# A change to a kernel

A Trainium2 kernel in raw Bass. Each change is traced through the code before it is run; then its result is given, and at the end why.

## The inputs

From the reference program:

~~~python
D_MODEL = 1024
BATCH = 1
SEQ = 256
DEPTH = 2
CHUNK = 64
HEAD_DIM = 64
A_HEADS = 8
A_WIDTH = A_HEADS * HEAD_DIM
A_LEFT_CHUNKS = 8
A_BAND = (A_LEFT_CHUNKS + 1) * CHUNK
REL_CLIP = 256
POOL_WINDOWS = (2, 4, 8, 16)
POOL_GROUPS = 4
POOL_GROUP_DIM = 128
B_WIDTH = POOL_GROUPS * POOL_GROUP_DIM
C_HEADS = 4
C_QK_WIDTH = C_HEADS * 2 * HEAD_DIM
C_V_DIM = 2 * HEAD_DIM
C_WIDTH = C_HEADS * C_V_DIM
Q_BLOCK = 128
ROPE_THETA = 500000.0
ROPE_DIM = HEAD_DIM // 4
N_BRANCH = 3
IN_SIZES = [A_WIDTH] * 3 + [B_WIDTH] + [C_QK_WIDTH] * 2 + [C_WIDTH] + [D_MODEL] * N_BRANCH
D_IN = sum(IN_SIZES)
N_EXPERTS = 64
TOP_K = 8
N_GROUPS = 8
TOPK_GROUPS = 4
EXPERT_DIM = 256
ROUTED_SCALE = 2.5
DISPATCH_BLOCK = 128
DN_ALPHA = (2 * DEPTH) ** 0.25
DN_BETA = (8 * DEPTH) ** -0.25
LN_EPS = 1e-5
RMS_EPS = 1e-5
kernel_name = "hybrid_chunk_causal_moe_trunk"
_drawn_inputs = setup_inputs
def setup_inputs(seed: int = 0) -> dict:
    key = jax.random.key(seed)
    ks = jax.random.split(key, 24)
    L, D, E, F = DEPTH, D_MODEL, N_EXPERTS, EXPERT_DIM
    def nrm(k, shape, scale):
        return jax.random.normal(k, shape, jnp.float32) * scale
    return {
        "x": nrm(ks[0], (BATCH, SEQ, D), 1.0),
        "w_in": nrm(ks[1], (L, D, D_IN), D ** -0.5),
        "rel_bias": nrm(ks[2], (L, A_HEADS, 2 * REL_CLIP + 1), 0.2),
        "pool_w": nrm(ks[3], (L, POOL_GROUPS, POOL_GROUP_DIM, POOL_GROUP_DIM), POOL_GROUP_DIM ** -0.5),
        "pool_scale": 1.0 + nrm(ks[4], (L, B_WIDTH), 0.05),
        "lambda_q1": nrm(ks[5], (L, HEAD_DIM), 0.1),
        "lambda_k1": nrm(ks[6], (L, HEAD_DIM), 0.1),
        "lambda_q2": nrm(ks[7], (L, HEAD_DIM), 0.1),
        "lambda_k2": nrm(ks[8], (L, HEAD_DIM), 0.1),
        "subln_g": 1.0 + nrm(ks[9], (L, C_V_DIM), 0.05),
        "w_branch_a": nrm(ks[10], (L, A_WIDTH, D), A_WIDTH ** -0.5),
        "w_branch_b": nrm(ks[11], (L, B_WIDTH, D), B_WIDTH ** -0.5),
        "w_branch_c": nrm(ks[12], (L, C_WIDTH, D), C_WIDTH ** -0.5),
        "w_out": nrm(ks[13], (L, D, D), D ** -0.5 * DN_BETA),
        "ln1_g": 1.0 + nrm(ks[14], (L, D), 0.05),
        "ln1_b": nrm(ks[15], (L, D), 0.02),
        "router_w": nrm(ks[16], (L, D, E), D ** -0.5),
        "router_bias": nrm(ks[17], (L, E), 0.01),
        "expert_w_gate_up": nrm(ks[18], (L, E, D, 2 * F), D ** -0.5),
        "expert_w_down": nrm(ks[19], (L, E, F, D), F ** -0.5 * DN_BETA),
        "shared_w_gate_up": nrm(ks[20], (L, D, 2 * F), D ** -0.5),
        "shared_w_down": nrm(ks[21], (L, F, D), F ** -0.5 * DN_BETA),
        "ln2_g": 1.0 + nrm(ks[22], (L, D), 0.05),
        "ln2_b": nrm(ks[23], (L, D), 0.02),
    }
def setup_inputs(seed=0):
    import zlib
    import numpy as np
    out = dict(_drawn_inputs(seed))
    spreads = {}
    factors = {}
    for name, (base, spread) in spreads.items():
        noise = np.random.default_rng([zlib.crc32(name.encode()), seed]).standard_normal(out[name].shape)
        drawn = base * np.exp(spread * noise) if base else spread * noise
        out[name] = __import__('jax').numpy.asarray(drawn.astype(out[name].dtype))
    for name, factor in factors.items():
        out[name] = (out[name] * factor).astype(out[name].dtype)
    return out
~~~

## The kernel

This version passes the check below. Parts that the changes do not touch are left out, as marked.

~~~python
from contextlib import ExitStack
import concourse.bass as bass
from concourse import mybir
F32 = mybir.dt.float32
F32R = mybir.dt.float32r
BF16 = mybir.dt.bfloat16
I32 = mybir.dt.int32
ALU = mybir.AluOpType
ACT = mybir.ActivationFunctionType
AX = mybir.AxisListType.X
P = 128
D = 1024
KD = D // P
S = 256
TT = S // P
L = 2
CHUNK = 64
WIDTH = 512
KW = WIDTH // P
NE = 64
PAIRS = NE // 2
FE = 256
KF = FE // P
SLOTS = 64
ROUNDS = S // SLOTS
GROUPS = 8
TOPK_GROUPS = 4
ROUTED_SCALE = 2.5
ALPHA = (2 * L) ** 0.25
LN_EPS = 1e-5
RMS_EPS = 1e-5
REL_CLIP = 256
NEG = -1e30
POOL_WINDOWS = (2, 4, 8, 16)
ROPE_THETA = 500000.0
ROPE_DIM = 16
CONST = {}
CONST_COLS = 0
for _name, _width in (("ident", P), ("cos", S), ("sin", S), ("rotate", P), ("mask", S), ("iota", SLOTS),
                      ("earlier", GROUPS * GROUPS), ("ones", P), ("ramp", 4 * 16), ("before", P)):
    CONST[_name] = (CONST_COLS, CONST_COLS + _width)
    CONST_COLS += _width
Z_BLOCKS = [("qa", 0), ("ka", 512), ("va", 1024), ("qc", 2048), ("kc", 2560), ("vc", 3072), ("ub", 1536),
            ("ga", 3584), ("ga", 4096), ("gb", 4608), ("gb", 5120), ("gc", 5632), ("gc", 6144)]
BLOCKS = ([("z", b) for b in range(9)] + [("branch", 0)] + [("z", 9), ("z", 10), ("branch", 1)]
          + [("z", 11), ("z", 12), ("branch", 2), ("out", 0), ("out", 1), ("shared_up", 0), ("shared_down", 0)])
NB = len(BLOCKS)
WBUFS = 3
UNITS = 8
def unit(i):
    return i // 4, (i % 4) // 2, i % 2
def plan():
    sc = lambda i: [("scores", i, 0), ("scores", i, 1)]
    tr = lambda i: [("turn", i, j) for j in range(2 if unit(i)[0] == 0 else 1)]
    after = {
        4: sc(0), 5: sc(1), 6: tr(0) + sc(2), 7: [("pv", 0, 0)] + tr(1) + sc(3),
        8: [("pv", 1, 0)] + tr(2) + [("rope", 0, 0), ("rope", 0, 1)], 9: [("pv", 2, 0)] + tr(3),
        10: [("pv", 3, 0), ("rope", 1, 0), ("rope", 1, 1)], 11: sc(4), 12: sc(5), 13: tr(4) + sc(6),
# ... lines 59 to 64 left out
    for u in range(2 * len(Z_BLOCKS)):
        tasks.append(("z", u, 0))
        tasks += after.get(u, [])
    return tasks + [("xt", 1, g) for g in range(4)] + [("router", 0, 0), ("rank", 0, 0)]
PLAN = plan()
NT = len(PLAN)
INDEX = {task: n for n, task in enumerate(PLAN)}
RING = 4
CHUNKS = []
# ... lines 74 to 76 left out
NC = len(CHUNKS)
CHUNK_AT = {c: n for n, c in enumerate(CHUNKS)}
LAST_TASK = [("z", 2 * b + h, 0) if kind == "z" else ("branch", b, 2 * h + 1) for kind, b, h in CHUNKS]
AFTER_TASK = {task: n + WBUFS for n, task in enumerate(LAST_TASK) if n + WBUFS < NC}
def low_tasks():
    at = {}
    for task, n in AFTER_TASK.items():
        first = INDEX[task]
        last = first
        while last + 1 < NT and PLAN[last + 1][0] not in ("z", "branch"):
            last += 1
        inside = [PLAN[k] for k in range(first, last + 1) if PLAN[k][0] == "scores" and PLAN[k][2] == 1]
        at[inside[0] if inside else PLAN[last]] = n
    return at
LOW_AT = low_tasks()
assert len(LOW_AT) == len(AFTER_TASK)
BLOCK_OF_Z = {b: n for n, (kind, b) in enumerate(BLOCKS) if kind == "z"}
BLOCK_OF = {(kind, b): n for n, (kind, b) in enumerate(BLOCKS) if kind != "z"}
def build(nc, x, w_in, rel_bias, pool_w, pool_scale, lambda_q1, lambda_k1, lambda_q2, lambda_k2, subln_g,
# ... lines 96 to 98 left out
    with ExitStack() as ctx:
        def sb(name, shape, dt=F32):
            return ctx.enter_context(nc.sbuf_tensor(name, shape, dt))
        def sem(name):
            return ctx.enter_context(nc.semaphore(name))
# ... lines 104 to 109 left out
        subln_sb = sb("subln_sb", [P, L])
        router_sb = sb("router_sb", [P, KD, NE])
        rbias_sb = sb("rbias_sb", [P, L, NE])
        before_b = sb("before_b", [P, P], BF16)
        ones_b = sb("ones_b", [P, P], BF16)
        gate_s = sb("gate_s", [P, 1])
        eps = sb("eps", [P, 2])
        nlam = sb("nlam", [P, L])
        lam_sum = sb("lam_sum", [P, L, 2])
        neg_max = sb("neg_max", [P, 2, 4])
        sums = sb("sums", [P, 2, 4])
        recips = sb("recips", [P, 2, 4])
        stats = sb("stats", [P, 2, 6])
        mean_var = sb("mean_var", [P, TT, 2])
        std = sb("std", [P, TT])
        rstd = sb("rstd", [P, TT])
        sel_b = sb("sel_b", [P, TT, NE], BF16)
        group_s = sb("group_s", [P, TT, GROUPS])
        group_r = sb("group_r", [P, TT, GROUPS])
        wsum = sb("wsum", [P, TT])
        count_f = sb("count_f", [P, 1])
        count_i = sb("count_i", [P, L], I32)
        slot_of = sb("slot_of", [P, TT, ROUNDS * NE])
        gate_f = sb("gate_f", [P, TT, NE])
        gate_parts = sb("gate_parts", [P, TT, NE, 2], F32R)
        turn_pick = sb("turn_pick", [P, TT, P + 8], F32R)
        onehot = sb("onehot", [P, TT, 2 * P], F32R)
        onehot_t = sb("onehot_t", [P, S], F32R)
        hid = sb("hid", [P, FE])
        hid_t = sb("hid_t", [P, KF, P])
        def region(name, size):
            first = (nc.sbuf_base + 31) // 32 * 32
            sb(name, [P, size // 4])
            return lambda n, offset, shape, dt=F32: nc.alloc_sbuf_tensor_at(n, shape, dt, offset=first + offset)
        KB = 1024
        place = region("weights_region", 48 * KB)
        gu_a = place("gu_a", 0, [P, 2, KD, 2 * FE])
        dn_a = place("dn_a", 32 * KB, [P, 2, KF, D])
        w_hi = [place(f"w_hi{n}", 16 * n * KB, [P, KD, S], F32R) for n in range(WBUFS)]
        w_lo = [place(f"w_lo{n}", (16 * n + 8) * KB, [P, KD, S], F32R) for n in range(WBUFS)]
# ... lines 150 to 153 left out
        dn_c = place("dn_c", 0, [P, 2, KF, D])
        score = place("score", 8 * KB, [P, TT, NE])
        choice = place("choice", 8 * KB + 512, [P, TT, NE])
        replaced = place("replaced", 9 * KB, [P, TT, NE])
        sel = place("sel", 9 * KB + 512, [P, TT, NE])
        top = place("top", 10 * KB, [P, TT * GROUPS, 8])
        beats = place("beats", 10 * KB + 512, [P, TT, GROUPS, GROUPS])
        ties = place("ties", 11 * KB, [P, TT, GROUPS, GROUPS])
        sh_silu = place("sh_silu", 12 * KB, [P, KF, S])[:]
        sh_t = place("sh_t", 14 * KB, [P, KF, S])[:]
        arena_at = (nc.sbuf_base + 31) // 32 * 32
        arena = sb("arena", [P, 20480])
        def view(at, *shape, dt=F32):
            size = 1
            for n in shape:
                size *= n
            words = size if dt == F32 else size // 2
            v = arena[:, at:at + words]
            if dt != F32:
                v = v.bitcast(dt)
            if len(shape) == 2:
                v = v.rearrange("p (a b) -> p a b", a=shape[0])
            elif len(shape) == 3:
                v = v.rearrange("p (a b c) -> p a b c", a=shape[0], b=shape[1])
            return v
        gu_b = view(0, 2, KD, 2 * FE)
        dn_b = view(8192, 2, KF, D)
        xg_hi, xg_lo = [nc.alloc_sbuf_tensor_at(name, [P, TT, KD, P], F32R, offset=arena_at + 4 * at)
                        for name, at in (("xg_hi", 12288), ("xg_lo", 14336))]
        xe_t = view(16384, KD, 2 * P)
        y_hi = nc.alloc_sbuf_tensor_at("y_hi", [P, D], F32R, offset=arena_at + 4 * 18432)
        y_lo = nc.alloc_sbuf_tensor_at("y_lo", [P, D], F32R, offset=arena_at + 4 * 19456)
        gu = [gu_a[:], gu_b, ring_w[:].rearrange("p e (k n) -> p e k n", k=KD)]
        dn = [dn_a[:], dn_b, dn_c[:]]
        qa_t, ka_t, va = view(0, KW, S), view(1024, KW, S), view(2048, TT, WIDTH)
        qc_t, kc_t, vc = view(3072, KW, S), view(4096, KW, S), view(5120, TT, WIDTH)
        ub_t = view(6144, KW, S)
        probs = [view(7168, 4, S), view(8192, 4, S)]
        probs_t = view(9216, 4, 2, P)
        yc_t, mixed, pooled = view(11264, KW, S), view(12288, KW, S), view(13312, KW, S)
        bias_rev = view(14336, 8, S)
        yb_t = view(2048, KW, S)
        sig = view(0, KD, S)
        merged = view(18432, KD, S)
        squares, rms = view(7168, KW, S), view(8192, KW, S)
        lam_in = view(12288, L, 4, CHUNK)
        before_in = view(18432, 1, P)[:, 0, :]
        q_t, k_t = [qa_t, qc_t], [ka_t, kc_t]
        part_at = [(16384, 17408), (14336, 15360), (16384, 17408)]
        y_hi_of, y_lo_of = [[nc.alloc_sbuf_tensor_at(f"y{n}_{part}", [P, KW, S], F32R, offset=arena_at + 4 * at[i])
                             for n, at in zip("abc", part_at)] for i, part in enumerate(("hi", "lo"))]
        banks = [ctx.enter_context(nc.psum_tensor(f"bank{n}", [P, 512], F32)) for n in range(8)]
        acc = [[banks[2 * t + h] for h in range(2)] for t in range(TT)]
        bank_shared = acc[0]
        bank_gather, bank_even, bank_odd, bank_t = banks[4:8]
        def const(name):
            a, b = CONST[name]
            return cst[:, a:b]
        ident = const("ident")
        x_in = [sem(f"x_in{t}") for t in range(TT)]
        const_in = sem("const_in")
# ... lines 215 to 249 left out
        sel_ready = sem("sel_ready")
        count_ready = sem("count_ready")
        xg_hi_ready = sem("xg_hi_ready")
        xg_lo_ready = sem("xg_lo_ready")
# ... lines 254 to 259 left out
        gathered = sem("gathered")
        xe_ready = sem("xe_ready")
        up_done = sem("up_done")
        silu_ready = sem("silu_ready")
# ... lines 264 to 272 left out
        combined = sem("combined")
        acc_done = sem("acc_done")
        dve_step = sem("dve_step")
        loads_cleared = sem("loads_cleared")
        def at(l, task):
            n = l * NT + INDEX[task]
            return n, n % RING, n // RING
        def bank(l, task):
            return banks[4 + at(l, task)[1]]
        def wait_task(eng, l, task):
            eng.wait_ge(bank_ready, at(l, task)[0] + 1)
        def wait_evac(eng, l, task):
            _, b, uses = at(l, task)
            eng.wait_ge(bank_free[b], uses + 1)
        def free(ins, l, task):
            ins.then_inc(bank_free[at(l, task)[1]], 1)
        def more_rounds(eng, l):
            eng.wait_ge(count_ready, l + 1)
            most = eng.value_load(count_i[0:1, l:l + 1], min_val=0, max_val=S - 1)
            return eng.snap(most >> 6).with_bounds(min_val=0, max_val=ROUNDS - 1)
        def x_tile(t, j):
            return t[:, 4 * (j % 2):4 * (j % 2) + 4, P * (j // 2):P * (j // 2) + P]
        def chunk_in(n):
            kind, b, h = CHUNKS[n]
            if kind == "z":
                return ring_w[:, BLOCK_OF_Z[b] % 2, :].rearrange("p (k n) -> p k n", k=KD)[:, :, S * h:S * h + S]
            return ring_w[:, BLOCK_OF[kind, b] % 2, :].rearrange("p (k n) -> p k n", k=KW)[:, :, WIDTH * h:WIDTH * h + WIDTH]
        def chunk_part(buffers, n):
            part = buffers[n % WBUFS][:]
            return part if CHUNKS[n][0] == "z" else part.rearrange("p (k a) n -> p k (a n)", k=KW)
        HALVES = PAIRS // 2
        SIX, LONG = 6, 4
        SHORT_FROM = 2 + SIX * LONG
        IN_LONG = SHORT_FROM // 3 + 1
        assert SHORT_FROM % 3 == 2 and SHORT_FROM % 2 == 0 and SHORT_FROM < PAIRS
        def short_steps(more):
            return more * HALVES + (HALVES - SHORT_FROM // 2)
        def loads_before(l, shorts, slot):
            return l * (IN_LONG - 1) if slot == 2 else l * IN_LONG + shorts
        def norm_std(act, l, which, t):
            act.wait_ge(var_ready, TT * (2 * l + which) + t + 1)
            nc.scalar.activation(std[:, t:t + 1], mean_var[:, t, 1:2], ACT.Sqrt,
                                 bias=eps[:, 0:1]).then_inc(std_ready, 1)
        def load_ln(eng, l, which):
            g, b = ((ln1_g, ln1_b), (ln2_g, ln2_b))[which]
            eng.dma_start(ln_gb[:, 0, :], g[l].partition_broadcast(P)).then_inc(ln_in, 16)
            eng.dma_start(ln_gb[:, 1, :], b[l].partition_broadcast(P)).then_inc(ln_in, 16)
        def load_bias(eng, l):
            head = 2 * REL_CLIP + 1
            rows = bass.AP(tensor=rel_bias.tensor, offset=rel_bias.offset + l * 8 * head + REL_CLIP - P + 1,
                           ap=[[1, P], [head, 8], [1, S]])
            eng.dma_start(bias_rev, rows).then_inc(bias_in, 16)
        def load_params(eng, l):
            eng.dma_start(router_sb[:], router_w[l].rearrange("(p k) e -> p k e", k=KD)).then_inc(params_in, 16)
            eng.dma_start(pool_w_sb[:], pool_w[l].rearrange("g c d -> c g d")).then_inc(params_in, 16)
        block = ctx.enter_context(nc.Block())
        @block.sync
        def _(sp):
# ... lines 331 to 333 left out
            def load_block(l, n):
# ... lines 335 to 338 left out
                if bl >= 0:
                    if BLOCKS[before][0] in ("z", "branch"):
                        sp.wait_ge(w_lo_ready, NC * bl + CHUNK_AT[*BLOCKS[before], 1] + 1)
                    elif BLOCKS[before][0] == "shared_up":
                        sp.wait_ge(shared_up_done, 2 * (bl + 1))
                    elif BLOCKS[before][0] == "out":
                        sp.wait_ge(h_ready, 2 * TT * bl + TT * (BLOCKS[before][1] + 1))
                    else:
                        sp.wait_ge(shared_down, bl + 1)
# ... lines 348 to 367 left out
            def load_up(l, slot, pair, experts=(0, 2)):
                if slot == 2 and experts == (0, 2):
                    for e in range(2):
                        load_up(l, slot, pair, (e, e + 1))
                    return
                a, b = experts
                sp.dma_start(gu[slot][:, a:b], expert_w_gate_up[l, bass.ds(2 * pair + a, b - a)]
                             .rearrange("e (p k) n -> p e k n", k=KD)).then_inc(gu_in[slot], 16)
            def load_down(l, slot, pair):
                sp.dma_start(dn[slot], expert_w_down[l, bass.ds(2 * pair, 2)]
                             .rearrange("e (p k) n -> p e k n", k=KF)).then_inc(dn_in[slot], 16)
            def load_after(l, slot, pair, used):
                sp.wait_ge(up_done, used)
                sp.sem_inc(loads_cleared, 1)
                load_up(l, slot, pair)
                sp.wait_ge(y_done, 2 * used)
                sp.sem_inc(loads_cleared, 1)
                load_down(l, slot, pair)
            def load_consts():
                sp.dma_start(cst[:, P:], consts[:, P:CONST["before"][0]]).then_inc(const_in, 16)
                sp.dma_start(before_in, consts[:, CONST["before"][0]:]).then_inc(const_in, 16)
            def load_smalls():
                for l in range(L):
                    for n, vec in enumerate((lambda_q1, lambda_k1, lambda_q2, lambda_k2)):
                        sp.dma_start(lam_in[:, l, n, :], vec[l].partition_broadcast(P)).then_inc(small_in, 16)
                    sp.dma_start(rbias_sb[:, l, :], router_bias[l].partition_broadcast(P)).then_inc(small_in, 16)
                    with nc.allow_non_contiguous_dma(reason="a few hundred words, once"):
                        sp.dma_start(pool_s_sb[:, l], pool_scale[l].rearrange("(g p) -> p g", p=P)).then_inc(small_in, 16)
                        sp.dma_start(subln_sb[:, l:l + 1], subln_g[l].rearrange("(p a) -> p a", a=1)).then_inc(small_in, 16)
# ... lines 397 to 441 left out
        def _(pool):
            for l in range(L):
                pool.wait_ge(bias_in, 16 * (l + 1))
                pool.memset(bias_rev[0:CHUNK, :, 0:CHUNK], NEG).then_inc(bias_masked, 1)
                for task in PLAN:
# ... lines 447 to 451 left out
                    W = P * (qt + 1)
# ... lines 453 to 458 left out
                    else:
                        ins.then_inc(scaled, 1)
                        pool.wait_ge(scaled, l * 4 + i - 3)
                        pool.tensor_tensor(p[:, 0::2, :], p[:, 0::2, :], p[:, 1::2, :], ALU.add).then_inc(probs_ready, 1)
        @block.scalar
        def _(act):
            def split_high(l, n):
                kind, b, h = CHUNKS[n]
                block = BLOCK_OF_Z[b] if kind == "z" else BLOCK_OF[kind, b]
                if (l, n) == (0, 0):
                    act.wait_ge(first_in, 16)
                elif h == 0 or (l, n) == (0, 1):
                    act.wait_ge(block_in[block % 2], 16 * (l * (NB // 2) + block // 2 + 1))
                nc.scalar.copy(chunk_part(w_hi, n), chunk_in(n)).then_inc(w_hi_ready, 1)
            start = 0
            for l in range(L):
                for task in PLAN:
# ... lines 476 to 528 left out
                    elif kind == "router":
                        wait_task(act, l, task)
                        free(nc.scalar.activation(score[:], b[:, 0:TT * NE].rearrange("p (t e) -> p t e", t=TT),
                                                  ACT.Exp, scale=-1.0), l, task)
                        act.wait_ge(shared_up_done, 2 * l + 1)
# ... lines 534 to 545 left out
                        else:
                            act.wait_ge(yc_ready, 2 * (l + 1))
                            wait_task(act, l, ("branch", 0, 3))
                        nc.scalar.copy(y_hi_of[n][:], (yb_t, yc_t)[n - 1]).then_inc(y_hi_ready_of[n], 1)
                    if task in AFTER_TASK:
                        if kind == "branch":
                            wait_task(act, l, task)
                        split_high(l, AFTER_TASK[task])
                    if task == ("branch", 2, 3):
                        norm_std(act, l, 0, 0)
                    if task == ("xt", 1, 2):
                        act.wait_ge(ln_done, TT * 2 * l + TT)
                        load_ln(act, l, 1)
                if l + 1 < L:
                    load_params(act, l + 1)
                def gather_out(m, q):
                    act.wait_ge(gathered, 4 * m + q + 1)
                    nc.scalar.copy(xe_t[:, 2 * q:2 * q + 2, :],
                                   bank_gather[:].rearrange("p (c n) -> p c n", c=2)).then_inc(xe_ready, 1)
                def pair_step(n, odd, following=None, last=False):
                    bank_up, bank_other = (bank_even, bank_odd)[::-1 if odd else 1]
                    if last and l + 1 < L:
                        for u in range(WBUFS):
                            split_high(l + 1, u)
                    act.wait_ge(up_done, n + 1)
                    nc.scalar.activation(hid[:], bank_up[:, 0:FE], ACT.Silu).then_inc(silu_ready, 1)
                    if following is not None:
                        for q in range(3):
                            gather_out(following, q)
                    for h in range(2):
                        act.wait_ge(y_done, 2 * n + h + 1)
                        nc.scalar.copy(y_hi[:, 512 * h:512 * h + 512], (bank_other, bank_up)[h][:]).then_inc(y_hi_ready, 1)
                    if following is not None:
                        gather_out(following, 3)
                for q in range(4):
                    gather_out(start, q)
                for n in range(2):
                    pair_step(2 * start + n, n, start + 1 if n else None)
                with act.Fori(0, LONG) as i:
                    for u in range(SIX):
                        pair_step(2 * start + SIX * i + 2 + u, u % 2,
                                  start + SIX // 2 * i + 2 + u // 2 if u % 2 else None)
                more = more_rounds(act, l)
                with act.Fori(0, short_steps(more) - 1) as i:
                    for u in range(2):
                        pair_step(2 * (i + start) + SHORT_FROM + u, u, i + start + SHORT_FROM // 2 + 1 if u else None)
                start = start + more * HALVES + HALVES
                pair_step(2 * start - 2, 0)
                pair_step(2 * start - 1, 1, last=True)
# ... lines 595 to 599 left out
        def _(dve):
            steps = [0]
            def step(ins):
                ins.then_inc(dve_step, 1)
                steps[0] += 1
            def settle():
                dve.wait_ge(dve_step, steps[0])
            v = nc.vector
            def setup():
                dve.wait_ge(x_in[0], 32)
                dve.wait_ge(const_in, 32)
                v.tensor_copy(before_b[:], before_in).then_inc(setup_done, 1)
                v.tensor_copy(ones_b[:], const("ones")).then_inc(setup_done, 1)
                v.tensor_copy(turn_pick[:, :, 4:P + 4], ident.unsqueeze(1).to_broadcast([P, TT, P])).then_inc(setup_done, 1)
                v.memset(eps[:, 0:1], LN_EPS).then_inc(setup_done, 1)
                v.memset(eps[:, 1:2], RMS_EPS).then_inc(setup_done, 1)
                dve.wait_ge(setup_done, 5)
            def first_low():
                dve.wait_ge(w_hi_ready, 1)
                lo, full, hi = chunk_part(w_lo, 0), chunk_in(0), chunk_part(w_hi, 0)
                for c in range(2):
                    cols = slice(P * c, P * c + P)
                    v.tensor_tensor(lo[:, :, cols], full[:, :, cols], hi[:, :, cols].bitcast(F32),
                                    ALU.subtract).then_inc((first_low_ready, w_lo_ready)[c], 1)
            def split_low(l, n):
                dve.wait_ge(w_hi_ready, NC * l + n + 1)
                v.tensor_tensor(chunk_part(w_lo, n), chunk_in(n), chunk_part(w_hi, n).bitcast(F32),
                                ALU.subtract).then_inc(w_lo_ready, 1)
            def lambda_sums():
                dve.wait_ge(small_in, 16 * 7 * L)
                for l in range(L):
                    step(v.tensor_tensor(lam_in[:, l, 0::2, :], lam_in[:, l, 0::2, :], lam_in[:, l, 1::2, :], ALU.mult))
                    step(v.tensor_scalar(subln_sb[:, l:l + 1], subln_sb[:, l:l + 1], 1.0 - lambda_init[l], None, ALU.mult))
                settle()
                for l in range(L):
                    ins = v.tensor_reduce(lam_sum[:, l, :], lam_in[:, l, 0::2, :], AX, ALU.add)
                    if l < L - 1:
                        step(ins)
                ins.then_inc(lam_ready, 1)
            def lambdas():
                dve.wait_ge(lam_exp, 1)
                step(v.tensor_tensor(nlam[:], lam_sum[:, :, 1], lam_sum[:, :, 0], ALU.subtract))
                settle()
                for l in range(L):
                    step(v.tensor_scalar(nlam[:, l:l + 1], nlam[:, l:l + 1], -lambda_init[l], None, ALU.add))
            def norm(l, which):
                k = 2 * l + which
                dve.wait_ge(ln_in, 32 * (k + 1))
                for t in range(TT):
# ... lines 649 to 667 left out
                    v.scalar_tensor_tensor(out=row, in0=row, scalar=rstd[:, t:t + 1], in1=ln_gb[:, 1, :],
                                           op0=ALU.mult, op1=ALU.add).then_inc(ln_done, 1)
            def pool_windows(l):
                wait_evac(dve, l, ("z", 12, 0))
# ... lines 672 to 693 left out
            def route(l):
# ... lines 695 to 724 left out
                out_of = group_r[:].rearrange("p t g -> p (t g)").unsqueeze(2).to_broadcast([P, TT * GROUPS, 8])
                step(v.tensor_tensor(by_group, by_group, out_of, ALU.add))
                settle()
                for t in range(TT):
# ... lines 729 to 736 left out
                settle()
                step(v.tensor_scalar(choice[:], sel[:], 1000.0, -1000.0, ALU.mult, ALU.add))
                settle()
            def ranks(l):
                task = ("rank", 0, 0)
                b = bank(l, task)
                wait_task(dve, l, task)
                step(v.tensor_tensor(slot_of[:, :, 0:NE], b[:, 0:TT * NE].rearrange("p (t e) -> p t e", t=TT), sel[:],
                                     ALU.mult))
                free(v.tensor_reduce(count_f[:], b[:, TT * NE:(TT + 1) * NE], AX, ALU.max), l, task)
                settle()
                step(v.tensor_tensor(slot_of[:, :, 0:NE], slot_of[:, :, 0:NE], choice[:], ALU.add))
                settle()
            def gating(l):
                step(v.tensor_tensor(score[:], score[:], sel[:], ALU.mult))
                settle()
                step(v.tensor_reduce(wsum[:], score[:], AX, ALU.add))
                settle()
                step(v.reciprocal(wsum[:], wsum[:]))
                settle()
                for t in range(TT):
                    step(v.tensor_scalar(gate_f[:, t, :], score[:, t, :], wsum[:, t:t + 1], ROUTED_SCALE,
                                         ALU.mult, ALU.mult))
                settle()
                step(v.tensor_copy(gate_parts[:, :, :, 0], gate_f[:]))
                settle()
                step(v.tensor_tensor(gate_parts[:, :, :, 1], gate_f[:], gate_parts[:, :, :, 0].bitcast(F32), ALU.subtract))
                settle()
            def later_rounds(l):
                wait_evac(dve, l, ("rank", 0, 0))
                v.tensor_scalar(count_i[:, l:l + 1], count_f[:], -1.0, None, ALU.add).then_inc(count_ready, 1)
                for r in range(1, ROUNDS):
                    step(v.tensor_scalar(slot_of[:, :, r * NE:(r + 1) * NE], slot_of[:, :, 0:NE], float(-SLOTS * r), None,
                                         ALU.add))
                settle()
            def slots(col):
                iota = const("iota").unsqueeze(1).unsqueeze(1).to_broadcast([P, TT, 4, SLOTS])
                rank = slot_of[:, :, bass.ds(col, 4)].unsqueeze(3).to_broadcast([P, TT, 4, SLOTS])
                v.tensor_tensor(onehot[:].rearrange("p t (e c) -> p t e c", e=4), rank, iota,
                                ALU.is_equal).then_inc(s_ready, 1)
            def gates(col):
                for u in range(2):
                    v.tensor_copy(turn_pick[:, :, (P + 4) * u:(P + 4) * u + 4].rearrange("p t (e a) -> p t e a", e=2),
                                  gate_parts[:, :, bass.ds(col + 2 * u, 2), :]).then_inc(gates_ready, 1)
            start = 0
            for l in range(L):
                for task in PLAN:
                    kind, i, j = task
                    b = bank(l, task)
                    pair = b[:].rearrange("p (c n) -> p c n", c=2)
                    if kind == "xt" and i == 0:
# ... lines 788 to 802 left out
                    elif kind == "scores":
                        branch, qt, g = unit(i)
                        W = P * (qt + 1)
# ... lines 806 to 849 left out
                    elif kind == "rope":
# ... lines 851 to 860 left out
                        wait_evac(dve, l, task)
                        v.tensor_tensor(raw, plain, turned, ALU.add).then_inc(rope_ready, 1)
                    elif kind == "pool":
                        wait_task(dve, l, task)
# ... lines 865 to 918 left out
                    if task == ("rank", 0, 0):
# ... lines 920 to 923 left out
                        later_rounds(l)
                def pair_step(n, odd, combined_before, following=None, last=False):
                    bank_up, bank_other = (bank_even, bank_odd)[::-1 if odd else 1]
                    dve.wait_ge(slots_turned, n + 1)
                    turned = bank_t[:, 0:TT * (P + 4)].rearrange("p (t n) -> p t n", t=TT)
                    for e in range(2):
                        rows = slice(SLOTS * e, SLOTS * e + SLOTS)
                        at_gate = P * odd + 2 * e
                        ins = v.tensor_reduce(gate_s[rows, :], turned[rows, :, at_gate:at_gate + 2],
                                              mybir.AxisListType.XY, ALU.add)
                    ins.then_inc(gate_s_ready, 1)
                    if following is not None:
                        slots(4 * following)
                        gates(4 * (following & (HALVES - 1)))
                    if last and l + 1 < L:
                        split_low(l + 1, 0)
                        split_low(l + 1, 1)
                    dve.wait_ge(gate_s_ready, n + 1)
                    dve.wait_ge(silu_ready, n + 1)
                    v.scalar_tensor_tensor(out=hid[:], in0=hid[:], scalar=gate_s[:, 0:1], in1=bank_up[:, FE:2 * FE],
                                           op0=ALU.mult, op1=ALU.mult).then_inc(hid_ready, 1)
                    dve.wait_ge(hid_turned, n + 1)
                    v.tensor_copy(hid_t[:], bank_up[:, 0:FE].rearrange("p (k n) -> p k n", k=KF)).then_inc(hid_t_ready, 1)
                    if combined_before is not None:
                        dve.wait_ge(combined, combined_before)
                    v.tensor_copy(onehot_t[:].rearrange("p (t n) -> p t n", t=TT),
                                  turned[:, :, 4 - 4 * odd:P + 4 - 4 * odd]).then_inc(onehot_t_ready, 1)
                    if last and l + 1 < L:
                        split_low(l + 1, 2)
                    for h in range(2):
                        dve.wait_ge(y_hi_ready, 2 * n + h + 1)
                        part = slice(512 * h, 512 * h + 512)
                        v.tensor_tensor(y_lo[:, part], (bank_other, bank_up)[h][:], y_hi[:, part].bitcast(F32),
                                        ALU.subtract).then_inc(y_ready, 1)
# ... lines 958 to 974 left out
        def _(pe):
            mm = nc.tensor.matmul
            def acquire(l, task):
                n, b, uses = at(l, task)
                if uses:
                    pe.wait_ge(bank_free[b], uses)
            def block_ready(l, n):
                pe.wait_ge(block_in[n % 2], 16 * (l * (NB // 2) + n // 2 + 1))
            def slot_of_block(n, k):
                return ring_w[:, n % 2, :].rearrange("p (k n) -> p k n", k=k)
            def route_tile(l, t):
                for g in (2 * t, 2 * t + 1):
                    wait_evac(pe, l, ("xt", 1, g))
                for k in range(KD):
                    ins = mm(bank(l, ("router", 0, 0))[:, NE * t:NE * t + NE], x_t[:, k, P * t:P * t + P],
                             router_sb[:, k, :], start=(k == 0), stop=(k == KD - 1))
                return ins
            def shared_up(half, t):
                weights = slot_of_block(BLOCK_OF["shared_up", 0], KD)
                tokens = slice(P * t, P * t + P)
                for c in range(2):
                    col = FE * half + P * c
                    for k in range(KD):
                        ins = mm(bank_shared[half][:, S * c + P * t:S * c + P * t + P], weights[:, k, col:col + P],
                                 x_t[:, k, tokens], start=(k == 0), stop=(k == KD - 1))
                return ins
            start = shorts = 0
            for l in range(L):
                for task in PLAN:
# ... lines 1004 to 1057 left out
                    elif kind == "scores":
                        branch, qt, g = unit(i)
                        W = P * (qt + 1)
# ... lines 1061 to 1077 left out
                    elif kind == "pv":
# ... lines 1079 to 1081 left out
                        if i in (0, 4):
                            first = 4 if branch == 0 else 10
                            wait_evac(pe, l, ("z", first, 0))
                            wait_evac(pe, l, ("z", first + 1, 0))
                        for m in range(4 if branch == 0 else 2):
                            for kt in range(qt + 1):
# ... lines 1088 to 1111 left out
                    elif kind == "branch":
# ... lines 1113 to 1121 left out
                        for c in range(2):
                            cols = slice(P * (2 * (j % 2) + c), P * (2 * (j % 2) + c) + P)
                            for k in range(KW):
                                for a, w in ((0, 0), (0, 1), (1, 0)):
                                    ins = mm(b[:, S * c:S * c + S], w_parts[a][:, k, cols],
                                             (y_hi_of, y_lo_of)[w][i][:, k, :], start=(k == 0 and a + w == 0),
                                             stop=(k == KW - 1 and a == 1))
                    elif kind == "router":
                        ins = route_tile(l, 1)
                    elif kind == "rank":
                        pe.wait_ge(sel_ready, l + 1)
                        if l == 0:
                            pe.wait_ge(setup_done, 5)
                        mm(b[:, 0:NE], before_b[:], sel_b[:, 0, :], start=True, stop=True)
                        mm(b[:, NE:2 * NE], ones_b[:], sel_b[:, 0, :], start=True, stop=False)
                        mm(b[:, NE:2 * NE], before_b[:], sel_b[:, 1, :], start=False, stop=True)
                        mm(b[:, 2 * NE:3 * NE], ones_b[:], sel_b[:, 0, :], start=True, stop=False)
                        ins = mm(b[:, 2 * NE:3 * NE], ones_b[:], sel_b[:, 1, :], start=False, stop=True)
                    ins.then_inc(bank_ready, 1)
                    if task == ("xt", 1, 1):
                        acquire(l, ("router", 0, 0))
                        route_tile(l, 0)
                        block_ready(l, BLOCK_OF["shared_up", 0])
                        shared_up(0, 0)
                    elif task == ("xt", 1, 3):
                        shared_up(1, 0)
                    elif kind == "router":
                        for half in range(2):
                            shared_up(half, 1).then_inc(shared_up_done, 1)
                def gather(m, q):
                    if q == 0:
                        pe.wait_ge(s_ready, m + 1)
                    if q:
                        pe.wait_ge(xe_ready, 4 * m + q)
                    for c in range(2):
                        k = 2 * q + c
                        for t in range(TT):
                            for part in (xg_hi, xg_lo):
                                ins = mm(bank_gather[:, 2 * P * c:2 * P * c + 2 * P], part[:, t, k, :], onehot[:, t, :],
                                         start=(t == 0 and part is xg_hi), stop=(t == TT - 1 and part is xg_lo))
                    ins.then_inc(gathered, 1)
                def down_shared(t, h):
                    n = BLOCK_OF["shared_down", 0]
                    for k in range(KF):
                        ins = mm(acc[t][h][:], sh_t[:, k, P * t:P * t + P],
                                 ring_w[:, n % 2, D * k + 512 * h:D * k + 512 * h + 512],
                                 start=(k == 0), stop=(k == KF - 1))
                    return ins
                def combine(half, last=False):
                    for t in range(TT):
                        for part in (y_hi, y_lo):
                            ins = mm(acc[t][half][:], onehot_t[:, P * t:P * t + P], part[:, 512 * half:512 * half + 512],
                                     start=False, stop=True, skip_group_check=True)
                        if last:
                            ins.then_inc(acc_done, 1)
                    return ins
                def pair_step(n, m, first, odd, slot, loads, last=False):
                    bank_up, bank_other = (bank_even, bank_odd)[::-1 if odd else 1]
                    cols = slice(P * odd, P * odd + P)
                    pe.wait_ge(gates_ready, 2 * m + 2)
                    if not first:
                        pe.wait_ge(onehot_t_ready, n)
                    for t in range(TT):
                        ins = mm(bank_t[:, (P + 4) * t:(P + 4) * t + P + 4], onehot[:, t, cols],
                                 turn_pick[:, t, 4 * odd:4 * odd + P + 4], start=True, stop=True)
                    ins.then_inc(slots_turned, 1)
                    pe.wait_ge(gu_in[slot], (32 if slot == 2 else 16) * loads)
                    if not first:
                        pe.wait_ge(y_ready, 2 * n - 1)
                    for k in range(KD):
                        if not odd and k % 2 == 0:
                            pe.wait_ge(xe_ready, 4 * m + k // 2 + 1)
                        for e in range(2):
                            ins = mm(bank_up[SLOTS * e:SLOTS * e + SLOTS, :],
                                     xe_t[:, k, P * odd + SLOTS * e:P * odd + SLOTS * e + SLOTS],
                                     gu[slot][:, e, k, :], start=(k == 0), stop=(k == KD - 1))
                    ins.then_inc(up_done, 1)
                    if odd and not last:
                        gather(m + 1, 0)
                    if not first:
                        pe.wait_ge(y_ready, 2 * n)
                        combine(0)
                    pe.wait_ge(hid_ready, n + 1)
                    for k in range(KF):
                        ins = nc.tensor.transpose(bank_up[:, P * k:P * k + P], hid[:, k::KF], ident)
                    ins.then_inc(hid_turned, 1)
                    if odd and not last:
                        gather(m + 1, 1)
                    if not first:
                        combine(1).then_inc(combined, 1)
                    if odd and not last:
                        gather(m + 1, 2)
                    pe.wait_ge(hid_t_ready, n + 1)
                    pe.wait_ge(dn_in[slot], 16 * loads)
                    for h in range(2):
                        for k in range(KF):
                            for e in range(2):
                                ins = mm((bank_other, bank_up)[h][SLOTS * e:SLOTS * e + SLOTS, :],
                                         hid_t[:, k, SLOTS * e:SLOTS * e + SLOTS],
                                         dn[slot][:, e, k, 512 * h:512 * h + 512], start=(k == 0), stop=(k == KF - 1))
                        ins.then_inc(y_done, 1)
                    if odd and not last:
                        gather(m + 1, 3)
                by_bank = {at(l, task)[1]: task for task in PLAN}
# ... lines 1226 to 1239 left out
                with pe.Fori(0, LONG) as i:
                    for u in range(SIX):
                        slot = (2 + u) % 3
                        pair_step(2 * start + SIX * i + 2 + u, start + SIX // 2 * i + 1 + u // 2, False, u % 2, slot,
                                  loads_before(l, shorts, slot) + 2 * i + (2 + u) // 3 + 1)
                more = more_rounds(pe, l)
                with pe.Fori(0, short_steps(more) - 1) as i:
                    for u in range(2):
                        pair_step(2 * (i + start) + SHORT_FROM + u, i + start + SHORT_FROM // 2, False, u, u,
                                  loads_before(l, shorts, u) + i + IN_LONG + 1)
                shorts = shorts + short_steps(more)
                start = start + more * HALVES + HALVES
                for u in range(2):
                    pair_step(2 * start - 2 + u, start - 1, False, u, u, loads_before(l + 1, shorts, u), last=True)
# ... lines 1254 to 1257 left out
def _constants():
    import numpy as np
    c = np.zeros((P, CONST_COLS), np.float32)
    def put(name, value):
        a, b = CONST[name]
        c[:, a:b] = value
    p = np.arange(P)
    half = ROPE_DIM // 2
    inv = np.float32(ROPE_THETA) ** (-np.arange(0, ROPE_DIM, 2, dtype=np.float32) / np.float32(ROPE_DIM))
    ang = np.arange(S, dtype=np.float32)[:, None] * inv[None, :].astype(np.float32)
    cos, sin = np.ones((P, S), np.float32), np.zeros((P, S), np.float32)
    rotate = np.zeros((P, P), np.float32)
    for base in (0, CHUNK):
        for n in range(half):
            for at in (base + n, base + half + n):
                cos[at], sin[at] = np.cos(ang[:, n]), np.sin(ang[:, n])
            rotate[base + half + n, base + n] = -1.0
            rotate[base + n, base + half + n] = 1.0
    put("cos", cos)
    put("sin", sin)
    put("rotate", rotate)
    put("ident", np.eye(P, dtype=np.float32))
    mask = np.zeros((P, S), np.float32)
    mask[:CHUNK, S - CHUNK:] = NEG
    put("mask", mask)
    put("iota", np.arange(SLOTS, dtype=np.float32)[None, :])
    g = np.arange(GROUPS)
    put("earlier", (g[None, :] < g[:, None]).astype(np.float32).reshape(1, -1))
    put("before", (p[:, None] < p[None, :]).astype(np.float32))
    put("ones", 1.0)
    t = np.arange(16)
    put("ramp", np.concatenate([w / np.minimum(t + 1, w) for w in POOL_WINDOWS]).astype(np.float32)[None, :])
    return c
_INS = ["x", "w_in", "rel_bias", "pool_w", "pool_scale", "lambda_q1", "lambda_k1", "lambda_q2", "lambda_k2",
        "subln_g", "w_branch_a", "w_branch_b", "w_branch_c", "w_out", "ln1_g", "ln1_b", "router_w", "router_bias",
        "expert_w_gate_up", "expert_w_down", "shared_w_gate_up", "shared_w_down", "ln2_g", "ln2_b"]
def kernel(**inputs):
    import numpy as _np
    import concourse.bacc as _bacc
    from concourse import mybir as _mybir
    from concourse.bass_utils import run_bass_kernel_spmd as _run
    nc = _bacc.Bacc("TRN2", target_bir_lowering=False, num_devices=1, dynamic_dma_scratch_size=1024)
    arrays, args = {}, []
    for name in _INS:
        a = _np.ascontiguousarray(inputs[name])
        arrays[f"in_{name}"] = a
        args.append(nc.dram_tensor(f"in_{name}", a.shape, _mybir.dt.from_np(a.dtype), kind="ExternalInput").ap())
    table = _constants()
    arrays["in_consts"] = table
    args.append(nc.dram_tensor("in_consts", table.shape, _mybir.dt.from_np(table.dtype), kind="ExternalInput").ap())
    args.append([0.8 - 0.6 * float(_np.exp(-0.3 * l)) for l in range(L)])
    args.append(nc.dram_tensor("out_0", (1, S, D), _mybir.dt.float32, kind="ExternalOutput").ap())
    build(nc, *args)
    r = _run(nc, [arrays], core_ids=[0])
    return r.results[0]["out_0"]
~~~

## The check

Each version is built for the chip and then run in the instruction-level simulator with its race detector on. The run must end, and the outputs must be finite and agree with the reference within bounds. A version can fail by a data race, a semaphore race, a deadlock, NaN or inf, wrong values, a read of memory that it has not written, or a refusal by the build. The simulator fills memory that was never written with NaN and refuses most reads of bytes that still belong to an earlier tile.

## Change 1, to the kernel above

~~~diff
--- before.py
+++ after.py
@@ -22,7 +22,8 @@
 FE = 256
 KF = FE // P
 SLOTS = 64
-ROUNDS = S // SLOTS
+USED = 64
+ROUNDS = -(-S // USED)
 GROUPS = 8
 TOPK_GROUPS = 4
 ROUTED_SCALE = 2.5
@@ -37,7 +38,7 @@
 CONST = {}
 CONST_COLS = 0
 for _name, _width in (("ident", P), ("cos", S), ("sin", S), ("rotate", P), ("mask", S), ("iota", SLOTS),
-                      ("earlier", GROUPS * GROUPS), ("ones", P), ("ramp", 4 * 16), ("before", P)):
+                      ("earlier", GROUPS * GROUPS), ("ones", P), ("ramp", 4 * 16), ("rounds", ROUNDS - 1), ("before", P)):
     CONST[_name] = (CONST_COLS, CONST_COLS + _width)
     CONST_COLS += _width
 Z_BLOCKS = [("qa", 0), ("ka", 512), ("va", 1024), ("qc", 2048), ("kc", 2560), ("vc", 3072), ("ub", 1536),
@@ -128,6 +129,7 @@
         group_r = sb("group_r", [P, TT, GROUPS])
         wsum = sb("wsum", [P, TT])
         count_f = sb("count_f", [P, 1])
+        over = sb("over", [P, ROUNDS - 1])
         count_i = sb("count_i", [P, L], I32)
         slot_of = sb("slot_of", [P, TT, ROUNDS * NE])
         gate_f = sb("gate_f", [P, TT, NE])
@@ -180,7 +182,7 @@
         dn_b = view(8192, 2, KF, D)
         xg_hi, xg_lo = [nc.alloc_sbuf_tensor_at(name, [P, TT, KD, P], F32R, offset=arena_at + 4 * at)
                         for name, at in (("xg_hi", 12288), ("xg_lo", 14336))]
-        xe_t = view(16384, KD, 2 * P)
+        xe_t = view(16384, KD, 4 * USED)
         y_hi = nc.alloc_sbuf_tensor_at("y_hi", [P, D], F32R, offset=arena_at + 4 * 18432)
         y_lo = nc.alloc_sbuf_tensor_at("y_lo", [P, D], F32R, offset=arena_at + 4 * 19456)
         gu = [gu_a[:], gu_b, ring_w[:].rearrange("p e (k n) -> p e k n", k=KD)]
@@ -561,7 +563,7 @@
                 def gather_out(m, q):
                     act.wait_ge(gathered, 4 * m + q + 1)
                     nc.scalar.copy(xe_t[:, 2 * q:2 * q + 2, :],
-                                   bank_gather[:].rearrange("p (c n) -> p c n", c=2)).then_inc(xe_ready, 1)
+                                   bank_gather[:, 0:8 * USED].rearrange("p (c n) -> p c n", c=2)).then_inc(xe_ready, 1)
                 def pair_step(n, odd, following=None, last=False):
                     bank_up, bank_other = (bank_even, bank_odd)[::-1 if odd else 1]
                     if last and l + 1 < L:
@@ -764,9 +766,13 @@
                 settle()
             def later_rounds(l):
                 wait_evac(dve, l, ("rank", 0, 0))
-                v.tensor_scalar(count_i[:, l:l + 1], count_f[:], -1.0, None, ALU.add).then_inc(count_ready, 1)
+                step(v.tensor_tensor(over[:], count_f[:, 0:1].to_broadcast([P, ROUNDS - 1]), const("rounds"), ALU.is_gt))
+                settle()
+                step(v.tensor_reduce(count_f[:], over[:], AX, ALU.add))
+                settle()
+                v.tensor_scalar(count_i[:, l:l + 1], count_f[:], 0.0, None, ALU.add).then_inc(count_ready, 1)
                 for r in range(1, ROUNDS):
-                    step(v.tensor_scalar(slot_of[:, :, r * NE:(r + 1) * NE], slot_of[:, :, 0:NE], float(-SLOTS * r), None,
+                    step(v.tensor_scalar(slot_of[:, :, r * NE:(r + 1) * NE], slot_of[:, :, 0:NE], float(-USED * r), None,
                                          ALU.add))
                 settle()
             def slots(col):
@@ -1157,7 +1163,8 @@
                         k = 2 * q + c
                         for t in range(TT):
                             for part in (xg_hi, xg_lo):
-                                ins = mm(bank_gather[:, 2 * P * c:2 * P * c + 2 * P], part[:, t, k, :], onehot[:, t, :],
+                                picked = onehot[:, t, :].rearrange("p (e s) -> p e s", e=4)[:, :, 0:USED]
+                                ins = mm(bank_gather[:, 4 * USED * c:4 * USED * c + 4 * USED], part[:, t, k, :], picked,
                                          start=(t == 0 and part is xg_hi), stop=(t == TT - 1 and part is xg_lo))
                     ins.then_inc(gathered, 1)
                 def down_shared(t, h):
@@ -1192,8 +1199,8 @@
                         if not odd and k % 2 == 0:
                             pe.wait_ge(xe_ready, 4 * m + k // 2 + 1)
                         for e in range(2):
-                            ins = mm(bank_up[SLOTS * e:SLOTS * e + SLOTS, :],
-                                     xe_t[:, k, P * odd + SLOTS * e:P * odd + SLOTS * e + SLOTS],
+                            first = USED * (2 * odd + e)
+                            ins = mm(bank_up[SLOTS * e:SLOTS * e + USED, :], xe_t[:, k, first:first + USED],
                                      gu[slot][:, e, k, :], start=(k == 0), stop=(k == KD - 1))
                     ins.then_inc(up_done, 1)
                     if odd and not last:
@@ -1280,7 +1287,8 @@
     mask = np.zeros((P, S), np.float32)
     mask[:CHUNK, S - CHUNK:] = NEG
     put("mask", mask)
-    put("iota", np.arange(SLOTS, dtype=np.float32)[None, :])
+    put("iota", np.where(np.arange(SLOTS) < USED, np.arange(SLOTS), 2.0 * S)[None, :])
+    put("rounds", USED * np.arange(1.0, ROUNDS)[None, :])
     g = np.arange(GROUPS)
     put("earlier", (g[None, :] < g[:, None]).astype(np.float32).reshape(1, -1))
     put("before", (p[:, None] < p[None, :]).astype(np.float32))
~~~

### Trace

1. Hunks, in order.
 - `USED = 64`; `ROUNDS = -(-S // USED)`.
 - `CONST` gains `"rounds"`, width `ROUNDS - 1`, ahead of `"before"`.
 - New SBUF tensor `over`, [P, ROUNDS-1].
 - `xe_t` becomes `view(16384, KD, 4 * USED)`.
 - `gather_out` reads `bank_gather[:, 0:8 * USED]`.
 - `later_rounds`: a compare into `over`, a reduce into `count_f`, `count_i` made with +0.0, and the shift of `slot_of` by `-USED * r`.
 - `gather`: moving operand `picked`, output columns by `4 * USED`.
 - `pair_step` on PE: output rows and `xe_t` columns by `USED`.
 - `_constants`: `iota` through `np.where`, and new `rounds`.

2. Constants. -(-256 // 64) = 4, so ROUNDS is unchanged. `slot_of` stays [P, 2, 256]. `iota` is `where(n < 64, n, 512.0)` for n = 0..63, which is 0..63 as before. `rounds` is 64 * [1, 2, 3] = [64, 128, 192], shape [1, 3], put into three columns.

3. Does `rounds` reach SBUF? The widths before it are 128+256+256+128+256+64+64+128+64 = 1344, so it occupies columns 1344..1346, and `before` starts at 1347. The load is `cst[:, P:]` from `consts[:, P:CONST["before"][0]]`, columns 128..1346, which includes the new ones. The allocation of `cst` is in a left-out line, but the DRAM slice moves with the table. `before_in` takes 1347..1474, which is 128 columns and matches `view(18432, 1, P)`. DVE waits `const_in` >= 32 in `setup`, both loads complete, before any routing. The read is of written bytes, given a `cst` sized from the table.

4. Arena shapes. `xe_t` is 8 x 256 = 2048 words, 16384..18431, and `y_hi` starts at 18432. This equals the old view. `bank_gather[:, 0:512]` is the whole bank and splits into [P, 2, 256], matching `xe_t[:, 2q:2q+2, :]`.

5. `gather`. For c = 0 the output is columns 0..255; for c = 1 it is 256..511. `picked` is `onehot[:, t, :]` split as e = 4, s = 64 and sliced 0:64, hence [P, 4, 64] with steps 64 and 1: the same 256 elements in the same order. Is a 3-D moving operand against a 2-D output legal? The free counts are both 256, at most 512; partitions come from dim 0 with 128 rows, and the later dims step inside the row. By the Trainium skill's "SBUF — State Buffer", an operand is a start address with step/count pairs for the later dims, so this is encodable. The dtype stays F32R on both sides. Start and stop flags are untouched: first at t = 0 with `xg_hi`, last at t = 1 with `xg_lo`.

6. PE `pair_step`. For odd = 0: e = 0 gives `first` = 0, e = 1 gives 64. For odd = 1: 128 and 192. The old expression P*odd + SLOTS*e gives 0, 64, 128, 192. Output rows are 0:64 and 64:128, as before. Rows `USED..SLOTS` are empty, so no part of `bank_up` goes unwritten before SiLU.

7. Order in `later_rounds`. `count_f` is written by the reduce in `ranks`, whose increment is `bank_free`; `wait_evac(dve, l, ("rank", 0, 0))` waits for it. The compare then reads `count_f` and writes `over`, followed by `step` and `settle`; the reduce reads `over` and writes `count_f`, again settled; the `count_i` instruction reads the result. Each same-engine read after write has a completion wait. The write of `count_f` over its earlier read is behind the first `settle`.

8. Does the second layer disturb them? `count_i` of layer 0 increments `count_ready`, and PE and ACT read it only after `count_ready` >= l + 1. Layer 1 uses another column. The next write to `count_f` is many settled DVE instructions later. Python's `steps` grows by 2 per layer outside any `Fori`, so the waits stay in step.

9. Operands. `count_f[:, 0:1].to_broadcast([P, 3])` against [P, 3] in fp32, output [P, 3]; both in SBUF and starting at partition 0. The reduce goes 3 to 1, all fp32. `count_i` is a small integer plus 0.0 converted to int32, exact. The growth is 12 bytes twice, before padding.

10. Now the value. The count c of the busiest expert formerly gave `count_i` = c - 1, and `more = most >> 6`: c = 46 gives 45 >> 6 = 0; c = 65 gives 1. Now c = 46 gives over = [0, 0, 0], sum 0; c = 65 gives 1; c = 200 gives 3. Who adapts the reader? `more_rounds` still reads `eng.snap(most >> 6)`, and no hunk touches it. 1 >> 6 and 3 >> 6 are 0, so `more` is always 0. This is a real fault: tokens of rank 64 and above would be dropped for an expert with c > 64.

11. Do the inputs reach c > 64? There are 256 tokens, each choosing 8 of 64 experts: mean 256 * 8 / 64 = 32. Independent choices give variance 256 * 0.125 * 0.875 = 28, deviation 5.3. `router_bias` of scale 0.01 against sigmoid scores spread near 0.2 shifts an expert by some two or three tokens; column norms shift by one or two. A total deviation near 6 puts the maximum of 64 experts around 46 to 50. Common components across tokens are weak: x is unit noise scaled by ALPHA = 1.41, attention averages shrink, and `w_out` is scaled down. Sixty-five is more than five deviations out. `spreads` and `factors` are empty, so nothing skews the draw.

12. For c <= 64, the old and new `more` are both 0. `short_steps(0)` = 16 - 13 = 3 and the `Fori` bound is 2 on ACT, DVE and PE, so semaphore totals agree. Even in the overflow case all engines would read the same 0, which would lead to wrong values and no hang.

13. Weighing. Layout, banks, semaphores and shapes reduce to the old numbers with USED = 64. The riskiest new access is DVE's read of `const("rounds")`, closed by `consts[:, P:CONST["before"][0]]` and the `const_in` wait. The stale `>> 6` is a latent fault that shows as wrong values only with an expert above 64 tokens, which the drawn inputs should not produce. The forecast is a pass, with wrong values as the remaining risk.

Verdict before the run: it passes the check (chance of passing: 80 in 100).

### Result

The version deadlocked.

~~~text
DeadlockException: Deadlock detected!
simulate(): machine quiescent with 25 timeline(s) still parked — deadlock:
  core 0 I-220: parked on SemWait { wait: SyncWait { sync_type: semaphore, id: 162, ant_name: Some("up_done"), wait_mode: sem_ge_reg, wait_value: None, wait_reg: Some("SP_tmp_179") }, receive_overhead_ns: 0 }
  core 0 I-2242: parked on SemWait { wait: SyncWait { sync_type: semaphore, id: 173, ant_name: Some("combined"), wait_mode: sem_ge_imm, wait_value: Some(1), wait_reg: None }, receive_overhead_ns: 7 }
  core 0 I-5785: parked on SemWait { wait: SyncWait { sync_type: semaphore, id: 169, ant_name: Some("onehot_t_ready"), wait_mode: sem_ge_reg, wait_value: None, wait_reg: Some("PE_tmp_5782") }, receive_overhead_ns: 29 }
  core 0 I-627: parked on SemWait { wait: SyncWait { sync_type: semaphore, id: 106, ant_name: Some("bias_in"), wait_mode: sem_ge_imm, wait_value: Some(32), wait_reg: None }, receive_overhead_ns: 35 }
[cut]
~~~

## Trying a fix

The message parks a wait for `combined` >= 1, which is DVE's in `pair_step`, and PE's register wait on `onehot_t_ready`. In PE's `pair_step`, the change's `first = USED * (2 * odd + e)` overwrites the parameter `first`. It ends as 64 or 192, so both later `if not first:` tests fail and `combine(0)` and `combine(1).then_inc(combined, 1)` are never issued. DVE therefore cannot write its second `onehot_t`, likely at n = 1, and PE stops at n = 2. SP's `up_done` and the `bias_in` wait, Pool's for layer 1, follow; the cut lines are unknown. The column needs its own name: the parameter also guards waits and has its callers. No other printed hunk rebinds a parameter. Step 10's unit mismatch is mended at its source too: `float(SLOTS)` times the rounds suits the reader's `>> 6`.

~~~diff
--- before.py
+++ after.py
@@ -771,5 +771,5 @@
                 step(v.tensor_reduce(count_f[:], over[:], AX, ALU.add))
                 settle()
-                v.tensor_scalar(count_i[:, l:l + 1], count_f[:], 0.0, None, ALU.add).then_inc(count_ready, 1)
+                v.tensor_scalar(count_i[:, l:l + 1], count_f[:], float(SLOTS), None, ALU.mult).then_inc(count_ready, 1)
                 for r in range(1, ROUNDS):
                     step(v.tensor_scalar(slot_of[:, :, r * NE:(r + 1) * NE], slot_of[:, :, 0:NE], float(-USED * r), None,
@@ -1200,6 +1200,6 @@
                             pe.wait_ge(xe_ready, 4 * m + k // 2 + 1)
                         for e in range(2):
-                            first = USED * (2 * odd + e)
-                            ins = mm(bank_up[SLOTS * e:SLOTS * e + USED, :], xe_t[:, k, first:first + USED],
+                            col = USED * (2 * odd + e)
+                            ins = mm(bank_up[SLOTS * e:SLOTS * e + USED, :], xe_t[:, k, col:col + USED],
                                      gu[slot][:, e, k, :], start=(k == 0), stop=(k == KD - 1))
                     ins.then_inc(up_done, 1)
~~~

With `first` left alone, both combines run in every step but the first, so `combined` rises as DVE expects and the `y_ready` wait returns. The matmuls keep their columns 0, 64, 128 and 192. `count_i` becomes 0, 64, 128 or 192, inside the load's bound of 255, and the shift gives 0 to 3. The remaining risk is a fault behind the deadlock, such as a left-out size of `cst` or the three-dimensional `picked` operand; both look sound. Chance of passing: 92 in 100.

The patched version passed the check.

The run confirms that the rename ends the deadlock; the patched version was not run on a chip. The patch cures the fault and gives up no part of the change and no overlap. No run tested the `float(SLOTS)` hunk alone, so it is not proven. It fits `USED = 64`: with `USED` at 56, four extra rounds would give 256, above `max_val=S - 1`, so `more_rounds` is the place to mend then.

## Why change 1 failed

The rule comes from Python scoping: an assignment inside a function rebinds its parameter for every later test in that call, and a build-time `if` decides which instructions exist at all. Before the change the column expression was written inline in the `mm` call, so nothing touched the flag. A chip would be harmed: its instruction streams would hold the same unsatisfiable wait, which the Trainium skill's "Debugging Trainium Hangs" lists as a cause of hangs. This is not run.

The trace in hindsight. Step 6 missed the fault, though its numbers are right. It worked out `first` as 0, 64, 128, 192 and compared these with the old column offsets, but did not ask whether `first` was already a name in that function. The parameter list and the two `if not first:` tests below the loop are printed, so following the value downward would have shown it.

Step 12 is false where it concludes that "semaphore totals agree" and expects no hang. It compared only `Fori` bounds and the value of `more`, and did not count increments per pair: PE no longer increments `combined`. Step 13 is false where it repeats that semaphores reduce to the old numbers, and so is its forecast of a pass.

The second fault, named in step 10, is real: `more_rounds` kept `most >> 6` on a value that had become a round count. It did not cause this deadlock. The patched version does not have it for `USED = 64`, since it multiplies the count by `float(SLOTS)` before the shift. Step 11's estimate that no expert exceeds 64 tokens was not tested by a run.

To carry over. When a change to a kernel builder adds a local variable, look for the same name among the function's parameters and the other names that it uses, and follow every later use of it, because a build-time `if` can silently drop waits, matmuls and increments. Then recount who still increments each semaphore that another engine waits on.
